# A change to a kernel

A Trainium2 kernel in raw Bass. Each change is traced through the code before it is run; then its result is given, and at the end why.

## The inputs

From the reference program:

~~~python
D_MODEL = 1024
BATCH = 1
SEQ = 256
DEPTH = 2
MLSTM_INNER = 2 * D_MODEL
MLSTM_HEADS = 4
MLSTM_HEAD_DIM = MLSTM_INNER // MLSTM_HEADS
MLSTM_CONV = 4
QKV_BLOCK = 4
MLSTM_CHUNK = 128
S5_GROUP = 16
S5_GROUPS = D_MODEL // S5_GROUP
S5_STATE = 64
S5_CHUNK = 128
DT_MIN = 0.001
DT_MAX = 0.1
D_FF = 2816
N_EXPERTS = 8
TOP_K = 2
N_EVEN = (DEPTH + 1) // 2
N_ODD = DEPTH // 2
DEEPNORM_ALPHA = (2 * DEPTH) ** 0.25
DEEPNORM_BETA = (8 * DEPTH) ** -0.25
LN_EPS = 1e-5
GRID_W = 64
CTX_LEN = 256
N_MIXERS = 3
EPS = 1e-6
ROPE_BASE = 10000.0
Q_BLOCK = 128
N_MOD = 6
MLA_HEADS = 8
MLA_NOPE = 128
MLA_ROPE = 64
MLA_V = 128
MLA_Q_RANK = 384
MLA_KV_RANK = 256
HG_HEADS = 8
HG_DK = D_MODEL // HG_HEADS
HG_DV = D_MODEL // HG_HEADS
HG_CHUNK = 64
DF_HEADS = 8
DF_DQK = D_MODEL // (2 * DF_HEADS)
DF_DV = 2 * DF_DQK
D_FF_2 = -(-(8 * D_MODEL) // (3 * 256)) * 256
N_MLA = (DEPTH + N_MIXERS - 1) // N_MIXERS
N_HG = (DEPTH + N_MIXERS - 2) // N_MIXERS
N_DF = DEPTH // N_MIXERS
def setup_inputs(seed=0):
    out = dict(first_inputs(seed))
    for name, value in second_inputs(seed + 1).items():
        if name != "x":
            out[name + "_2"] = value
    return out
def setup_inputs(seed=0):
    import zlib
    import numpy as np
    out = dict(_drawn_inputs(seed))
    spreads = {}
    factors = {'ada_b': 3.279,
     'ln_mix_g': 2.729,
     'ln_mix_b': 2.83,
     'ln_ffn_g': 2.924,
     'ln_ffn_b': 2.824,
     'mlstm_conv_b': 6.962,
     'mlstm_norm_w': 8.0,
     'mlstm_skip': 8.0,
     's5_lambda_re': 64.0,
     's5_lambda_im': 40.512,
     's5_b_re': 64.0,
     's5_b_im': 64.0,
     's5_c_re': 46.016,
     's5_c_im': 64.0,
     's5_log_dt': 55.424,
     's5_b_glu': 6.132,
     'norm1_w_2': 7.053,
     'norm2_w_2': 6.452,
     'mla_q_norm_w_2': 8.0,
     'mla_kv_norm_w_2': 8.0,
     'mla_qn_w_2': 8.0,
     'mla_qr_w_2': 8.0,
     'mla_kn_w_2': 8.0,
     'mla_kr_w_2': 8.0,
     'hg_o_norm_w_2': 27.082}
    for name, (base, spread) in spreads.items():
        noise = np.random.default_rng([zlib.crc32(name.encode()), seed]).standard_normal(out[name].shape)
        drawn = base * np.exp(spread * noise) if base else spread * noise
        out[name] = jnp.asarray(drawn.astype(out[name].dtype))
    for name, factor in factors.items():
        out[name] = (out[name] * factor).astype(out[name].dtype)
    return out
~~~

## The kernel

This version passes the check below. Parts that the changes do not touch are left out, as marked.

~~~python
from contextlib import ExitStack
import numpy as np
import concourse.bass as bass
from concourse import mybir
P = 128
F32 = mybir.dt.float32
ALU = mybir.AluOpType
ACT = mybir.ActivationFunctionType
AX = mybir.AxisListType
D = 1024
T = 256
DC = D // P
LN_EPS = 1e-5
RMS_EPS = 1e-6
ALPHA = 4 ** 0.25
DI = 2 * D
IC = DI // P
NH = 4
DH = DI // NH
HC = DH // P
CONV = 4
FF = 2816
FC = FF // P
FSTEPS = FC // 2
NE = 8
SLOTS = 96
QUADS = NE * FC // 4
SG, SP_, SH = 64, 64, 16
SL = T
NPAIR = SG // 2
SB = SL // 2
NUNIT = NPAIR // 2
AH = 8
NOPE, ROPE = 128, 64
QR, KVR = 384, 256
ATT_SCALE = (NOPE + ROPE) ** -0.5
RING = 6
SLOT = 2048
NB = 4
BANK = 512
LEVELS = [1, 2, 4, 8, 16, 32, 64]
ADA_STEPS = {"a": 4, "b": 20, "c": 18}
ADA_BATCH = {"a": 32, "b": 32, "c": 14}
LAYER_STEPS = 12
ADA_COUNT = {"a": 1, "b": 2, "c": 3}
ADA_AT = {"a": 0, "b": 16, "c": 0}
EARLY_Z = 2
GAP_STEPS, GAP_FIRST = 2, 18
def shape_constants():
    p = np.arange(P)
    parts = {}
    def put(name, a):
        full = np.zeros((P, a.shape[1]), np.float32)
        full[: a.shape[0]] = a
        parts[name] = full
    put("ident", np.eye(P))
# ... lines 57 to 66 stand in the diff
    col = np.tile(np.arange(64, dtype=np.float32), rows)
    inv = np.power(np.float32(10000.0), -np.arange(0, 32, 2, dtype=np.float32) / np.float32(32)).astype(np.float32)
    ar, ac = row[:, None] * inv, col[:, None] * inv
    ang = np.concatenate([ar, ar, ac, ac], axis=-1).astype(np.float32)
    put("rope_cos", np.tile(np.cos(ang).T, (2, 1)))
    put("rope_sin", np.tile(np.sin(ang).T, (2, 1)))
    rot = np.zeros((ROPE, ROPE), np.float32)
    for i in range(16):
        rot[i, 16 + i] = -1
        rot[16 + i, i] = 1
        rot[32 + i, 48 + i] = -1
        rot[48 + i, 32 + i] = 1
    put("rotT", np.kron(np.eye(2, dtype=np.float32), rot.T))
    masks = [np.eye(P, dtype=bool)]
    for b in LEVELS:
        same = p[:, None] // (2 * b) == p[None] // (2 * b)
        masks.append(same & (p[:, None] // b != p[None] // b))
    put("levels", np.concatenate(masks, 1).astype(np.float32))
    put("earlier", (p[:, None] < p[None]).astype(np.float32))
    put("slots", np.tile(p[None] + 1, (P, 1)))
    where, at = {}, 0
    for name, a in parts.items():
        where[name] = (at, at + a.shape[1])
        at += a.shape[1]
    return np.concatenate(list(parts.values()), 1).astype(np.float32), where
def reserve(counts):
    first, n = {}, 0
    for name, k in counts:
        first[name] = n
        n += k
    first["end"] = n
    return first
def chunk_at(q, g):
    return divmod(4 * q + g, FC)
def two_experts(q):
    return chunk_at(q, 0)[0] != chunk_at(q, 3)[0]
def ended_by(q):
    return [e for e in range(NE) if (FC * (e + 1) - 1) // 4 == q]
def expert_tiles():
    order, late = [], None
    for q in range(QUADS + 1):
        if q < QUADS:
            order.append(("gate_up", q, 0))
            if late is not None:
                order.append(("down", late, 1))
                late = None
# ... lines 113 to 157 left out
UNDER_INPUT, FIRST_INPUT = 10, 6
TILES = [("ada_a", 8), ("m_in0", FIRST_INPUT)]
for _s in range(UNDER_INPUT):
    TILES += [(f"ada_b{_s}", 2), (f"m_in{FIRST_INPUT + _s}", 1)]
TILES += [(f"ada_b{UNDER_INPUT}", 20), ("m_out", 8), ("ffn0", 3 * FSTEPS), ("ada_c", 28), ("glu", 8), ("ada_r", 8),
         ("moe", 3 * FSTEPS * NE), ("ada_gap0", 4), ("mla_in", 3), ("mla_uq", 4), ("mla_ukv", 2), ("mla_o", 4),
         ("ada_gap1", 4), ("ffn2", 34), ("ada_gap2", 4), ("hg_z", 8), ("hg_q", 4), ("hg_i", 4), ("hg_g", 4), ("hg_o", 4),
         ("ffn3", 34)]
JOBS = [("params", 1), ("xT", 4), ("late_params", 4), ("m_in", 8 + EARLY_Z), ("m_fold", 4), ("m_z", 8 - EARLY_Z), ("m_qk", 16), ("m_fsel", 1),
        ("m_v", 8), ("m_cT", 1), ("m_rows", NH), ("m_head", 4 * NH),
        ("m_out", 4), ("ln0", 4), ("ffn0", 2 * FSTEPS - 2), ("s_bT", 8), ("ffn0_last", 2), ("s_cT", 4), ("ln1", 4),
        ("s_direct", 1), ("s_pair", NPAIR), ("glu", 8), ("ln2", 4), ("router", 1), ("u_tok", 4), ("places", 1), ("ctxT", 4), ("ln3", 4), ("rms0", 3),
        ("mla_seq", len(MLA_SEQ) - AH // 2), ("mla_o", 8), ("rms1", 3),
        ("rms2", 3), ("hg_q", 4), ("hg_i", 8), ("hg_g0", 1),
        ("hg_g1", 1), ("hg_wk", 8), ("hg_g2", 1), ("hg_state", 4), ("hg_g3", 1), ("hg_sums", 1), ("hg_spread", 4), ("hg_o", 4), ("rms3", 3)]
def build_program(nc, w, const, out):
    _, cols = shape_constants()
    tile_of, job_of = reserve(TILES), reserve(JOBS)
    with ExitStack() as ctx:
        signals = {}
        def S(name):
            if name not in signals:
                signals[name] = ctx.enter_context(nc.semaphore(name))
            return signals[name]
        def sb(name, shape, scope=ctx):
            return scope.enter_context(nc.sbuf_tensor(name, shape, F32))
        loaded = [S(f"slot_loaded{i}") for i in range(RING)]
        tile_begun = S("tile_begun")
        bank_full = [S(f"bank_full{i}") for i in range(NB)]
        bank_out = [S(f"bank_out{i}") for i in range(NB)]
        psum = ctx.enter_context(nc.psum_tensor("psum", [P, 8, BANK], F32))
        ring = sb("ring", [P, RING, SLOT])
        cst = sb("cst", [P, const.shape[1] - 2 * P])
        par = sb("par", [P, 5 * P])
        xT = sb("xT", [P, DC, T])
        mod = sb("mod", [P, 4, 48, 2])
        mod1 = sb("mod1", [P, 4, 48, 2])
        csil = sb("csil", [P, DC, 2])
        csil_gap = sb("csil_gap", [P, DC, 2 * (2 * GAP_STEPS - 1)])
        small = sb("small", [P, 64])
        stat = sb("stat", [P, 2, T])
        zeros = sb("zeros", [P, P])
        router_w = sb("router_w", [P, DC, NE])
        one = sb("one", [P, 3])
        ln_eps, rms_eps = one[:, 1:2], one[:, 2:3]
        inverse_std = small[:, 8:12]
        ln_affine = small[:, 24:56].rearrange("p (i c) -> p i c", c=DC)
        def c_(name):
# ... lines 206 to 211 stand in the diff
            return base if it is None else it * inc + base
        more_loads = {tile_of["moe"] + n: 3 if two_experts(q) else 1
                      for n, (kind, q, _) in enumerate(EXPERT_TILES) if kind == "gate_up"}
        more_loads[tile_of["mla_in"] + 2] = 1
        more_loads.update({tile_of["mla_uq"] + i: 3 for i in range(4)})
        def wait_tile(pe, t, it=None, per=0):
            more = sum(n for m, n in more_loads.items() if m <= t and m % RING == t % RING)
            pe.wait_ge(loaded[t % RING], val(16 * (t // RING + 1 + more), it, 16 * (per // RING)))
        def wait_free(pe, j, it=None, per=0):
            if it is not None or j // NB > 0:
                pe.wait_ge(bank_out[j % NB], val(j // NB, it, per // NB))
        def wait_full(eng, j, it=None, per=0):
            eng.wait_ge(bank_full[j % NB], val(j // NB + 1, it, per // NB))
        def full(ins, j):
            ins.then_inc(bank_full[j % NB], 1)
        def out_of(ins, j):
            ins.then_inc(bank_out[j % NB], 1)
        def wait_out(eng, j, it=None, per=0):
            eng.wait_ge(bank_out[j % NB], val(j // NB + 1, it, per // NB))
        def bank(j):
            return psum[:, j % NB, :]
        def repeat(eng, n, g, body):
            whole = n // g
            if whole >= 2:
                with eng.Fori(0, whole) as it:
                    for j in range(g):
                        body(it, j)
                rest = whole * g
            else:
                rest = 0
            for j in range(rest, n):
                body(None, j)
        def after_two(eng, n, g, body):
            whole = (n - 2) // g
            with eng.Fori(0, whole) as it:
                for j in range(g):
                    body(it, 2 + j)
            for j in range(2 + whole * g, n):
                body(None, j)
        def step_of(it, j, g):
            return j if it is None else it * g + j
        def ada_rows(stage, b):
            return min(ADA_BATCH[stage], ADA_STEPS[stage] - b * ADA_BATCH[stage])
        def in_job(j):
            return job_of["m_in"] + j if j < 8 + EARLY_Z else job_of["m_z"] + j - 8 - EARLY_Z
        def step_job(name, i):
# ... lines 258 to 272 left out
        def rows_of(name, ap, width=P):
            nonlocal n_rows
            k = ap.shape[0]
# ... lines 276 to 370 left out
        def ada_tile(stage, s):
            if stage == "b":
                return tile_of[f"ada_b{s}"] if s < UNDER_INPUT else tile_of[f"ada_b{UNDER_INPUT}"] + 2 * (s - UNDER_INPUT)
# ... lines 374 to 502 left out
        def span(tensor, offset, dims):
            return bass.AP(tensor, offset, [[tensor.shape[1] * tensor.shape[2] * tensor.shape[3], P]] + dims)
# ... lines 505 to 564 left out
        def _(sp):
            def load(t, width, shape, src, it=None, per=0):
# ... lines 567 to 569 left out
                for pattern, dims in shape:
# ... lines 571 to 610 left out
            def stage_mlstm():
# ... lines 612 to 615 left out
                for j in range(16):
                    load_cols(in_tile(j), w["mlstm_w_in"][0], 256 * j, 256)
                    if FIRST_INPUT - 1 <= j < FIRST_INPUT - 1 + UNDER_INPUT:
# ... lines 619 to 628 left out
                for s in range(UNDER_INPUT, ADA_STEPS["b"]):
# ... lines 630 to 636 left out
            def stage_s5():
                sp.dma_start(order_[:], const[:, cst.shape[1]:].rearrange("p (i s) -> p i s", i=2)
# ... lines 639 to 749 left out
        def _(pe):
# ... lines 751 to 769 left out
            def turn(j, srcs, rows=P):
                wait_free(pe, j)
                for i, src in enumerate(srcs):
                    n = src.shape[0]
# ... lines 774 to 776 left out
            def ada_step(stage, s, n):
                if s == 0:
                    pe.wait_ge(S("csil_ready" if n == 1 else "csil_two_ready"), 1)
                for half in range(2):
                    ada_half(stage, s, n, half)
# ... lines 782 to 905 left out
            def stage_prep():
                pe.wait_ge(S("const_in"), 16)
# ... lines 908 to 913 left out
            def stage_ada0():
                for i in range(ADA_STEPS["a"]):
                    ada_step("a", i, 1)
# ... lines 917 to 920 left out
            def gate_weights():
                pe.wait_ge(S("lanes_ready"), 1)
                pe.wait_ge(S("mlstm_small_in"), 128)
                for o in range(4):
                    j = job_of["m_fold"] + o
                    wait_free(pe, j)
                    full(pe.matmul(bank(j)[:, 0:6 * IC * NH], lanes[:, o], wgates.rearrange("p c g -> p (c g)"),
                                   start=True, stop=True), j)
            def stage_mlstm():
                for j in range(16):
                    mm_pair(in_tile(j), in_job(j), lambda k: act_in[:, k],
                            before=(lambda k: pe.wait_ge(S("mlstm_in_ready"), k + 1)) if j == 0 else None)
                    if FIRST_INPUT - 1 <= j < FIRST_INPUT - 1 + UNDER_INPUT:
                        ada_step("b", j - FIRST_INPUT + 1, 1)
                    if j == 7 + EARLY_Z:
                        gate_weights()
                pe.wait_ge(S("block_diag_ready"), 2)
                pe.wait_ge(S("gate_fold_ready"), 1)
                pe.matmul(psum[:, GATES, 0:T], zeros[:], cst[:, 0:T], start=True, stop=False, skip_group_check=True)
                for c in range(IC):
                    j = job_of["m_qk"] + c
                    pe.wait_ge(S("conv_ready"), c + 1)
                    wait_free(pe, j)
                    full(pe.matmul(bank(j)[:, 0:T], bd[:, 0, c], xc[:, c], start=True, stop=True), j)
                    if c % 4 == 3:
                        for src, i in ((xc, 0), (xm, 2)):
                            for k in range(c - 3, c + 1):
                                g = 32 * (k % 4)
                                last = pe.matmul(psum[g:g + 2 * NH, GATES, 0:T], gate_w[:, i // 2, k],
                                                 src[:, k, 4 * (i // 2):4 * (i // 2) + T],
                                                 start=False, stop=c == IC - 1 and i == 2, skip_group_check=True)
                        if c == IC - 1:
                            last.then_inc(S("gates_full"), 1)
                ada_step("b", UNDER_INPUT, 1)
                j = job_of["m_fsel"]
                wait_free(pe, j)
                pe.wait_ge(S("gate_sums_ready"), 1)
                for i in range(2):
                    last = pe.matmul(bank(j)[0:NH, i * T:(i + 1) * T], c_("pick")[:, i * NH:(i + 1) * NH], gate_rows[:, 0],
                                     start=True, stop=True)
                full(last, j)
                for g in range(8):
                    a, c0 = g // 4, 4 * (g % 4)
                    j = job_of["m_v"] + g
                    wait_free(pe, j)
                    for c in range(4):
# ... lines 967 to 974 stand in the diff
                for a in range(2):
                    last = pe.matmul(bank(j)[:, a * NH:(a + 1) * NH], gate_rows[0:NH, 4, a * P:(a + 1) * P],
                                     ident[0:NH, 0:NH], start=True, stop=True)
                full(last, j)
                for h in range(NH):
                    j = job_of["m_rows"] + h
                    wait_free(pe, j)
                    full(pe.matmul(bank(j), ident[0:NH, h:h + 1].broadcast_to([NH, P]),
                                   gate_rows[0:NH, 5:7].rearrange("p a t -> p (a t)"), start=True, stop=True), j)
                def head_var(h):
                    pe.wait_ge(S("h_sq_ready"), h + 1)
                    for k in range(HC):
                        last = pe.matmul(psum[:, VAR, 0:T], ones, hsq[:, k], start=k == 0, stop=k == HC - 1)
                    last.then_inc(S("h_var_full"), 1)
                wait_out(pe, job_of["m_qk"] + IC - 1)
                for h in range(NH):
                    j = job_of["m_head"] + 4 * h
                    wait_free(pe, j)
                    for s in range(2):
                        for c in range(HC):
# ... lines 995 to 1001 stand in the diff
                    for g in range(2):
                        wait_free(pe, j + 2 + g)
                        for e in range(2):
                            for s in range(2):
                                at = h * DH + (2 * g + e) * P
                                last = pe.matmul(bank(j + 2 + g)[:, e * T:(e + 1) * T], vbuf[:, s, at:at + P],
                                                 scor[:, h % 2, s], start=s == 0, stop=s == 1)
# ... lines 1009 to 1016 stand in the diff
                    for g in range(4):
                        t, j = tile_of["m_out"] + 4 * half + g, job_of["m_out"] + g
                        wait_tile(pe, t)
                        if half == 0:
                            wait_free(pe, j)
                        for n in range(2):
                            for k in range(8):
                                last = pe.matmul(bank(j)[:, n * T:(n + 1) * T],
                                                 ring[:, t % RING, k * 256 + n * P:k * 256 + (n + 1) * P],
                                                 hT[:, 8 * half + k], start=half == 0 and n == 0 and k == 0,
                                                 stop=half == 1 and k == 7, skip_group_check=True)
                                if n == 0 and k == 0:
                                    last.then_inc(tile_begun, 1)
                        if half == 1:
                            full(last, j)
                        elif g == 1:
                            head_var(NH - 1)
                layer_norm(0, lambda g: wait_out(pe, job_of["m_out"] + g))
            def stage_ffn0():
                def turn_b_or_c(which):
                    if which == 0:
                        pe.wait_ge(S("bpad_ready"), 1)
                        for g in range(8):
                            pad = (bpad, abpad)[g // 4]
                            turn(job_of["s_bT"] + g, [pad[:, g // 2 % 2, 4 * (g % 2) + i] for i in range(4)])
                    else:
                        pe.wait_ge(S("s5_in"), 9 * 16)
                        for g in range(4):
                            turn(job_of["s_cT"] + g, [ctok[:, g // 2, 4 * (g % 2) + i].rearrange("p d s -> p (d s)")
                                                      for i in range(4)])
                ffn("ffn0", FSTEPS, lambda k: pe.wait_ge(S("ffn0_in_ready"), k + 1), turn_b_or_c)
                layer_norm(1, lambda g: pe.wait_ge(S("ln_sum_ready"), g + 1), lambda: ada_step("c", 0, 2))
                ada_step("c", 1, 2)
            def stage_s5():
                wait_out(pe, job_of["s_bT"] + 7)
                def drive(b):
                    c, jobs = b // 2, unit_jobs(b)
                    for j in jobs:
                        wait_free(pe, j)
                    if b % 2 == 0:
                        pe.wait_ge(S("s5_u_ready"), c + 1)
                    for i in range(2):
                        for e, held in enumerate((abT, bT)):
                            for n in range(2):
                                r = 32 * (2 * (b % 2) + n)
                                last = pe.matmul(bank(jobs[n])[:, i * SB:(i + 1) * SB], held[r:r + 32, i, c],
# ... lines 1063 to 1101 left out
                for b in range(NUNIT):
                    if b + 2 < NUNIT:
                        drive(b + 2)
                    if b % 4 < 3:
                        ada_step("c", 2 + 3 * (b // 4) + b % 4, 2)
# ... lines 1107 to 1138 left out
            def stage_moe():
# ... lines 1140 to 1258 left out
                def all_tokens():
# ... lines 1260 to 1273 left out
                    for b in range(4):
                        pe.matmul(psum[:, NB + b, :], zeros[:], cst[:, 0:BANK],
# ... lines 1276 to 1314 left out
                def context_sums():
                    wait_free(pe, job_of["rms0"])
                    pe.wait_ge(S("ctx_sq_ready"), 1)
                    half_sums(job_of["rms0"], lambda c: rms_sq[:, c, T:T2], T, T2)
                layer_norm(3, lambda g: pe.wait_ge(S("ln_sum_ready"), 8 + g + 1), between=context_sums)
            def mm_wide(j, t, col0, src, kc, width, first, before=None):
                wait_free(pe, j)
                for k in range(kc):
                    if before is not None:
                        before(k)
                    at = k * width + col0
                    last = pe.matmul(bank(j), ring[:, t % RING, at:at + P], src(k), start=k == 0, stop=k == kc - 1)
                    if first and k == 0:
                        last.then_inc(tile_begun, 1)
                full(last, j)
            def rms2(i, src, n=4):
                j = job_of[f"rms{i}"]
                def squares_ready(c):
                    pe.wait_ge(S("rms_sq_ready"), 8 * i + c + 1)
                if i:
                    token_sums(j, lambda c: src[:, c], n, squares_ready)
                else:
                    for c in range(DC):
                        squares_ready(c)
                        g = 32 * (c % 4)
                        last = pe.matmul(bank(j)[g:g + 32, 0:T], ones[:, 0:32], src[:, c, 0:T], start=c < 4, stop=c >= 4,
                                         skip_group_check=True)
                    full(last, j)
                    columns_of_sums(j, n)
                if i < 3:
                    ada_gap(i)
                pe.wait_ge(S("rms_inverse_ready"), i + 1)
                spread_inverse(j + 2, n)
                if i < 3:
                    gap_columns(i)
            def both_ready(i):
                def wait(k):
                    pe.wait_ge(S("a2_lat_ready"), 8 * i + k + 1)
                    pe.wait_ge(S("a2_ctx_ready"), 8 * i + k + 1)
                return wait
            def stage_mla():
                rms2(0, rms_sq)
                for key in MLA_SEQ:
                    kind, m, c = key
                    name, h, n, rows, dst, weight, slots = item_of(m) if kind in "PS" else 7 * (None,)
                    if kind == "R":
# ... lines 1361 to 1366 stand in the diff
                                      ).then_inc(S("rope_full"), 1)
                        continue
                    j = mla_job[key]
                    if kind == "V":
                        t = tile_of["mla_ukv"] + m
                        wait_free(pe, j)
                        for k in range(2):
                            cols4 = ring[:, t % RING, k * 1024:(k + 1) * 1024].rearrange("p (h n) -> p h n", n=256)[:, :, P:]
                            last = pe.matmul(bank(j).rearrange("p (h n) -> p h n", n=P), ckv[:, k, c * P:(c + 1) * P],
                                             cols4, start=k == 0, stop=k == 1)
                        full(last, j)
                        continue
                    if kind == "S":
                        pe.wait_ge(S("nsq_ready"), m + 1)
                        wait_free(pe, j)
                        summed = halves_summed[:] if name in ("qr", "kr") else ones
                        for k in range(n):
                            last = pe.matmul(bank(j), summed, nsq[:, slots[k]], start=k == 0, stop=k == n - 1)
                        full(last, j)
                        continue
                    if name in ("cq", "ckv"):
                        n0 = c + {"cq": 0, "ckv": 3}[name]
                        t = tile_of["mla_in"] + n0 // 2
                        if n0 % 2 == 0:
                            wait_tile(pe, t)
                        mm_wide(j, t, P * (n0 % 2), lambda k: a2[:, k], DC, 256, n0 % 2 == 0,
                                both_ready(0) if n0 == 0 else None)
                    elif name == "kr":
                        t = tile_of["mla_in"] + 2
                        mm_wide(j, t, P, lambda k: a2[:, k], DC, 256, False)
                    elif name == "qn":
                        if h == 0:
                            pe.wait_ge(S("item_normed"), 1)
                        t = tile_of["mla_uq"] + h // 2
                        if h % 2 == 0:
                            wait_tile(pe, t)
                        mm_wide(j, t, P * (h % 2), lambda k: cq[:, k], 3, 384, h % 2 == 0)
                    elif name == "qr":
                        mm_wide(j, tile_of["mla_uq"] + h, 2 * P, lambda k: cq[:, k], 3, 384, False)
                    else:
                        if h == 0:
                            pe.wait_ge(S("item_normed"), 2)
                        t = tile_of["mla_ukv"] + h // 4
                        if h % 4 == 0:
                            wait_tile(pe, t)
                        mm_wide(j, t, 256 * (h % 4), lambda k: ckv[:, k], 2, 1024, h % 4 == 0)
# ... lines 1413 to 1736 left out
                        last = pe.transpose(psum[:, NB + g, i * P:(i + 1) * P], xT[:, c0 + i, a * P:(a + 1) * P], ident)
                    last.then_inc(S("out_turned"), 1)
            stage_prep()
            stage_ada0()
            stage_mlstm()
            stage_ffn0()
            stage_s5()
            stage_moe()
            stage_mla()
            stage_ffn2()
            stage_hg()
            stage_ffn3()
            stage_out()
        @block.scalar
        def _(act):
            def root(j, dst, src, n, eps):
                wait_full(act, j)
                out_of(act.activation(dst, src, ACT.Sqrt, bias=eps[0:dst.shape[0]], scale=1.0 / n), j)
            def sums_out(j, n):
                wait_full(act, j)
                out_of(act.activation(part_sums[:, 0:n * P], bank(j)[:, 0:n * P], ACT.Copy), j)
            def layer_norm(i):
                for g in range(4):
                    act.wait_ge(S("ln_centred"), 4 * i + g + 1)
                    act.activation(sqr[:, 2 * g:2 * g + 2], res[:, 2 * g:2 * g + 2], ACT.Square).then_inc(S("ln_sq_ready"), 1)
                j = job_of[f"ln{i}"] + 2
                sums_out(j - 1, 2)
                root(j, inverse_std[:, 0:2], bank(j)[:, 0:2], D, ln_eps)
            def mod_rows_out(stage, b=0):
                act.wait_ge(S("ada_full"), ADA_COUNT[stage] + b)
                act.activation(mod_rows, psum[:, 6, :], ACT.Copy).then_inc(S("mod_rows_out"), 1)
            def silu_steps(name, steps, between=None, before_last=None):
                sil = ffn_bufs[name][1]
                def body(it, i):
                    j = step_job(name, i)
                    wait_full(act, j, it, 4)
                    if it is not None or i >= 2:
                        wait_out(act, step_job(name, i - 2) + 1, it, 4)
                    out_of(act.activation(sil[:, i % 2].rearrange("p a t -> p (a t)"), bank(j), ACT.Silu), j)
                body(None, 0)
                body(None, 1)
                if between is not None:
                    between()
                after_two(act, steps - 1, 2, body)
                if before_last is not None:
# ... lines 1782 to 1788 stand in the diff
                for i, name in enumerate(("c_2", "c_ctx_2")):
# ... lines 1790 to 1795 stand in the diff
                for i in range(16):
                    j = in_job(i)
                    wait_full(act, j)
                    src = bank(j).rearrange("p (a t) -> p a t", a=2)
                    if i < 8:
                        out_of(act.activation(xm[:, 2 * i:2 * i + 2, 4:4 + T], src, ACT.Copy), j)
                    else:
                        out_of(act.activation(zs[:, 2 * i - 16:2 * i - 14], src, ACT.Silu), j)
                for c in range(IC):
                    act.wait_ge(S("conv_sum_ready"), c + 1)
                    act.activation(xc[:, c], xc[:, c], ACT.Silu, bias=col("mlstm_conv_b", c)).then_inc(S("conv_ready"), 1)
                    if c >= 2:
                        j = job_of["m_qk"] + c - 2
                        wait_full(act, j)
                        out_of(act.activation(qk[:, c - 2, 0], bank(j)[:, 0:T], ACT.Copy), j)
                for c in range(IC - 2, IC):
                    j = job_of["m_qk"] + c
                    wait_full(act, j)
                    out_of(act.activation(qk[:, c, 0], bank(j)[:, 0:T], ACT.Copy), j)
                wait_out(act, job_of["m_fsel"])
                act.activation(gate_rows[0:NH, 2], gate_rows[0:NH, 2], ACT.Exp)
                act.drain()
                act.wait_ge(S("eps_ready"), 1)
                act.activation(gate_rows[0:NH, 2], gate_rows[0:NH, 2], ACT.Ln, bias=one[0:NH, 0:1]).then_inc(S("ln_f_ready"), 1)
                for g in range(8):
                    j, s, h = job_of["m_v"] + g, g // 4, g % 4
                    wait_full(act, j)
                    out_of(act.activation(vbuf[:, s, h * DH:(h + 1) * DH], bank(j), ACT.Copy, accum_out=v_sums[:, s, h:h + 1]), j)
                act.wait_ge(S("m_sum_ready"), 1)
                act.activation(gate_rows[0:NH, 6], gate_rows[0:NH, 6], ACT.Exp, scale=-1.0).then_inc(S("gate_rows_ready"), 1)
                for h in range(NH):
                    for s in range(2):
                        act.wait_ge(S("decay_sum_ready"), 2 * h + s + 1)
                        act.activation(decay[:, s], decay[:, s], ACT.Exp, bias=cT[:, s, h:h + 1]).then_inc(S("decay_ready"), 1)
                    if h:
                        head_squares(h - 1)
                        head_root(h - 1)
                mod_rows_out("b")
                head_squares(NH - 1)
                head_root(NH - 1)
                layer_norm(0)
            def head_squares(h):
                wait_out(act, job_of["m_head"] + 4 * h + 3)
                act.activation(hsq, hT[:, h * HC:(h + 1) * HC], ACT.Square).then_inc(S("h_sq_ready"), 1)
            def head_root(h):
                act.wait_ge(S("h_var_full"), h + 1)
                act.activation(h_rstd[:, h % 2], psum[:, VAR, 0:T], ACT.Sqrt, bias=ln_eps, scale=1.0 / DH
                               ).then_inc(S("h_root_ready"), 1)
# ... lines 1844 to 2160 left out
        def _(dve):
# ... lines 2162 to 2286 left out
                dve.tensor_tensor(gate_w[:, 0], gate_fold[:, 0, 0:IC], gate_fold[:, 0, IC:2 * IC], ALU.add)
                dve.tensor_copy(gate_w[:, 1], gate_fold[:, 0, 2 * IC:3 * IC]).then_inc(S("gate_fold_ready"), 1)
            def stage_ada0():
                for g in range(4):
                    params_out(job_of["late_params"] + g, 1 + g)
                ada("a", 0, 0, 0, 4)
            def stage_mlstm():
                modulate(0, 0, "mlstm_in_ready")
                block_diagonals()
                for c in range(IC):
                    wait_out(dve, in_job(c // 2))
                    dve.tensor_scalar(xc[:, c], xm[:, c, 1:1 + T], col("conv_w", c), None, ALU.mult)
                    for k in range(1, CONV):
                        dve.drain()
                        last = dve.scalar_tensor_tensor(xc[:, c], xm[:, c, 1 + k:1 + k + T], col("conv_w", k * IC + c),
                                                        xc[:, c], ALU.mult, ALU.add)
                    last.then_inc(S("conv_sum_ready"), 1)
                fold_gates()
                dve.wait_ge(S("gates_full"), 1)
                g = gate_rows
                dve.tensor_scalar(g[:, 0], psum[:, GATES, 0:T], col("b_gates"), None, ALU.add
                                  ).then_inc(S("gate_sums_ready"), 1)
                j = job_of["m_fsel"]
                wait_full(dve, j)
                f = bank(j)[0:NH, T:2 * T]
                dve.tensor_copy(g[0:NH, 0], bank(j)[0:NH, 0:T])
                dve.tensor_scalar(g[0:NH, 1], f, 0.0, None, ALU.min)
                dve.drain()
                out_of(dve.scalar_tensor_tensor(g[0:NH, 2], g[0:NH, 1], 2.0, f, ALU.mult, ALU.subtract), j)
                dve.memset(g[0:NH, 7], 1.0)
                dve.wait_ge(S("ln_f_ready"), 1)
                dve.tensor_tensor(g[0:NH, 1], g[0:NH, 1], g[0:NH, 2], ALU.subtract)
                dve.drain()
                dve.tensor_tensor_scan(g[0:NH, 3], g[0:NH, 7], g[0:NH, 1], 0.0, ALU.mult, ALU.add)
                dve.drain()
                dve.tensor_tensor(g[0:NH, 4], g[0:NH, 0], g[0:NH, 3], ALU.subtract)
                dve.drain()
                dve.tensor_tensor_scan(g[0:NH, 5], g[0:NH, 4], g[0:NH, 4], 0.0, ALU.max, ALU.max)
                dve.drain()
                dve.tensor_tensor(g[0:NH, 6], g[0:NH, 3], g[0:NH, 5], ALU.add)
                dve.tensor_scalar(g[0:NH, 5], g[0:NH, 5], -1.0, None, ALU.mult).then_inc(S("m_sum_ready"), 1)
                j = job_of["m_cT"]
                wait_full(dve, j)
                out_of(dve.tensor_copy(cT, bank(j)[:, 0:2 * NH].rearrange("p (s h) -> p s h", s=2)), j)
                wait_out(dve, job_of["m_qk"] + IC - 1)
                for h in range(NH):
# ... lines 2333 to 2338 stand in the diff
                        dve.tensor_tensor(decay[:, s], nm[:, h, 0], causal[:, s], ALU.add).then_inc(S("decay_sum_ready"), 1)
                def centre_values(h):
                    for s in range(2):
                        v = vbuf[:, s, h * DH:(h + 1) * DH]
                        last = dve.tensor_scalar(v, v, v_sums[:, s, h:h + 1], None, ALU.add)
                    last.then_inc(S("v_centred"), 1)
                def head_scale(h):
                    hh, rstd = hT[:, h * HC:(h + 1) * HC], h_rstd[:, h % 2:h % 2 + 1]
                    dve.wait_ge(S("h_root_ready"), h + 1)
                    dve.reciprocal(rstd, rstd)
                    dve.drain()
                    dve.tensor_tensor(hh, hh, rstd.broadcast_to([P, HC, T]), ALU.mult)
                    dve.wait_ge(S("skip_ready"), h + 1)
                    dve.drain()
                    dve.tensor_tensor(hh, hh, zs[:, h * HC:(h + 1) * HC], ALU.mult).then_inc(S("h_scaled"), 1)
                wait_out(dve, job_of["m_v"] + 7)
                dve.tensor_scalar(v_sums, v_sums, -1.0 / DH, None, ALU.mult)
                dve.drain()
                decays(0)
                centre_values(0)
                for h in range(NH):
                    j = job_of["m_head"] + 4 * h
                    dve.wait_ge(S("decay_ready"), 2 * h + 2)
                    wait_full(dve, j)
                    out_of(dve.scalar_tensor_tensor(scor[:, h % 2], bank(j).rearrange("p (s t) -> p s t", s=2), DH ** -0.5,
                                                  decay[:], ALU.mult, ALU.mult), j)
                    wait_full(dve, j + 1)
                    dve.tensor_tensor(recip_[:, 0], bank(j + 1)[:, 0:T], nm[:, h, 1], ALU.max)
                    dve.drain()
                    out_of(dve.scalar_tensor_tensor(recip_[:, 0], bank(j + 1)[:, 0:T], -1.0, recip_[:, 0],
                                                    ALU.mult, ALU.max), j + 1)
                    dve.drain()
                    dve.reciprocal(recip_[:, 1], recip_[:, 0])
                    dve.drain()
                    for g in range(2):
                        wait_full(dve, j + 2 + g)
                        out_of(dve.tensor_tensor(hT[:, h * HC + 2 * g:h * HC + 2 * g + 2],
                                               bank(j + 2 + g).rearrange("p (a t) -> p a t", a=2),
                                               recip_[:, 1:2].broadcast_to([P, 2, T]), ALU.mult), j + 2 + g)
                    if h + 1 < NH:
                        decays(h + 1)
                        centre_values(h + 1)
                    if h:
                        head_scale(h - 1)
                ada("b", 0, 16, 0, 8)
                ada("b", 1, 0, 8, 12)
# ... lines 2385 to 2395 left out
            def s5_parameters():
# ... lines 2397 to 2408 left out
                step_s(kk, th, 1 / (2 * np.pi), magic, ALU.mult, ALU.add)
                step_s(kk, kk, magic, None, ALU.subtract)
                c1 = 6.28125
                c2 = float(np.float32(round((2 * np.pi - c1) * 2 ** 21) / 2 ** 21))
                c3 = 2 * np.pi - c1 - c2
# ... lines 2414 to 2416 left out
                pi = float(np.nextafter(np.float32(np.pi), np.float32(0)))
# ... lines 2418 to 2788 left out
            def stage_hg():
# ... lines 2790 to 2871 left out
                for lev in range(1, N_LEV):
                    b = LEVELS[lev - 1] if lev < N_LEV - 1 else P
                    shape = [P, AH, T // (2 * b), b]
                    f_lo, f_hi = lo_half(f, b)[:, :, :, 0:1], hi_half(f, b)[:, :, :, 0:1]
                    if lev < N_LEV - 1:
                        dve.wait_ge(S("ek_ready"), lev + 1)
                        dve.tensor_tensor(lo_half(k, b), lo_half(k, b), f_hi.broadcast_to(shape), ALU.mult
                                          ).then_inc(S("kf_ready"), 1)
                    dve.wait_ge(S("att_full"), 4 * lev + 4)
                    dve.tensor_tensor(hi_half(qf, b), hi_half(qf, b), f_lo.broadcast_to(shape), ALU.mult
# ... lines 2882 to 2979 left out
        def _(pool):
            def bc(v, n):
                return v[:, :, None].broadcast_to([P, v.shape[1], n])
# ... lines 2983 to 2985 left out
            pool.wait_ge(S("mlstm_in_ready"), DC)
# ... lines 2987 to 3021 left out
            def double(to, n, tmp):
                er, ei = to[0][:, :, 0:n], to[1][:, :, 0:n]
                fr, fi = (a[:, :, n - 1:n].broadcast_to([P, a.shape[1], n]) for a in to[0:2])
# ... lines 3025 to 3037 left out
            parity = c_("parity")[:, None, :].broadcast_to([P, DC, P])
            for i in range(2):
                pool.tensor_tensor(cmT[:, i], cmT[:, i], parity, ALU.mult)
# ... lines 3041 to 3135 left out
            for lev in range(1, N_LEV):
                b = LEVELS[lev - 1] if lev < N_LEV - 1 else P
                shape = [P, AH, T // (2 * b), b]
                f_lo, f_hi = lo_half(f, b)[:, :, :, 0:1], hi_half(f, b)[:, :, :, 0:1]
                if lev < N_LEV - 1:
                    pool.wait_ge(S("ek_ready"), lev + 1)
                    pool.drain()
                    pool.tensor_tensor(hi_half(k, b), hi_half(k, b), f_lo.broadcast_to(shape), ALU.mult
# ... lines 3144 to 3146 left out
                pool.tensor_tensor(lo_half(qb, b), lo_half(qb, b), f_hi.broadcast_to(shape), ALU.mult
# ... lines 3148 to 3163 left out
def kernel(**inputs):
# ... lines 3165 to 3168 left out
    for name, a in inputs.items():
        if name.startswith("df_"):
            continue
        a = np.ascontiguousarray(a)
        arrays[f"in_{name}"] = a
        w[name] = nc.dram_tensor(f"in_{name}", a.shape, mybir.dt.from_np(a.dtype), kind="ExternalInput").ap()
    table, _ = shape_constants()
    arrays["shape_constants"] = table
    const = nc.dram_tensor("shape_constants", table.shape, F32, kind="ExternalInput").ap()
    out = nc.dram_tensor("out", (1, T, D), F32, kind="ExternalOutput").ap()
    build_program(nc, w, const, out)
    r = run_bass_kernel_spmd(nc, [arrays], core_ids=[0])
    return r.results[0]["out"]
~~~

## The check

Each version is built for the chip and then run in the instruction-level simulator with its race detector on. The run must end, and the outputs must be finite and agree with the reference within bounds. A version can fail by a data race, a semaphore race, a deadlock, NaN or inf, wrong values, a read of memory that it has not written, or a refusal by the build. The simulator fills memory that was never written with NaN and refuses most reads of bytes that still belong to an earlier tile.

## Change 1, to the kernel above

~~~diff
--- before.py
+++ after.py
@@ -57,10 +57,10 @@
     put("ones", np.ones((P, P)))
     put("block4", (p[:, None] // 4 == np.arange(32)[None]).astype(np.float32))
     s = p[:, None, None] + P * np.arange(2)[None, :, None]
-    put("causal", np.where(s <= np.arange(T)[None, None], 0.0, -1e30).reshape(P, 2 * T))
     put("pick", (p[:, None] % 32 == np.arange(32)[None]).astype(np.float32))
     put("half", (p[:, None] // 64 == np.arange(2)[None]).astype(np.float32))
     put("parity", ((p[None] // SH) % 2 == p[:, None] // 64).astype(np.float32))
+    put("causal", np.where(s <= np.arange(T)[None, None], 0.0, -1e30).reshape(P, 2 * T))
     put("before", np.tile((np.arange(NE)[None] < np.arange(NE)[:, None]).reshape(1, -1), (P, 1)))
     rows = T // 64
     row = np.repeat(np.arange(rows, dtype=np.float32), 64)
@@ -206,6 +206,7 @@
             a, b = cols[name]
             return cst[:, a:b]
         ident, ones = c_("ident"), c_("ones")
+        EARLY_CST = cols["parity"][1]
         def c_one(n):
             return ones[:, 0:1].broadcast_to([P, n])
         def val(base, it, inc):
@@ -967,8 +968,7 @@
                         last = pe.matmul(bank(j)[:, c * P:(c + 1) * P], xm[:, c0 + c, 4 + a * P:4 + (a + 1) * P],
                                          bd[:, 2, c0 + c], start=True, stop=True)
                     full(last, j)
-                for i in range(4):
-                    ada_step("b", UNDER_INPUT + 1 + i, 1)
+                ada_step("b", UNDER_INPUT + 1, 1)
                 j = job_of["m_cT"]
                 wait_free(pe, j)
                 pe.wait_ge(S("gate_rows_ready"), 1)
@@ -995,7 +995,7 @@
                             last = pe.matmul(bank(j)[:, s * T:(s + 1) * T], xc[:, h * HC + c, s * P:(s + 1) * P],
                                              qk[:, h * HC + c, 0], start=c == 0, stop=c == HC - 1)
                     full(last, j)
-                    ada_step("b", UNDER_INPUT + 5 + h + (h > 0), 1)
+                    ada_step("b", UNDER_INPUT + 2 + 2 * h, 1)
                     wait_out(pe, j)
                     stats(j + 1, lambda s: scor[:, h % 2, s], 2)
                     pe.wait_ge(S("v_centred"), h + 1)
@@ -1009,8 +1009,7 @@
                         full(last, j + 2 + g)
                     if h:
                         head_var(h - 1)
-                    if h == 0:
-                        ada_step("b", UNDER_INPUT + 6, 1)
+                    ada_step("b", UNDER_INPUT + 3 + 2 * h, 1)
                 ada_columns("b", 0, 1)
                 for half in range(2):
                     pe.wait_ge(S("h_out_ready"), 2 * half + 2)
@@ -1361,6 +1360,7 @@
                         pe.wait_ge(S("item_normed"), (item_at("qr", m - 1) if m else item_at("kr", 0)) + 1)
                         if m == 0:
                             wait_free(pe, mla_job[key])
+                            pe.wait_ge(S("tables_in"), 16)
                             full(pe.matmul(bank(mla_job[key])[:, 0:T], c_("rotT"), turned_rope(m), start=True, stop=True), mla_job[key])
                         else:
                             pe.matmul(rope_bank(m), c_("rotT"), turned_rope(m), start=True, stop=True
@@ -1782,7 +1782,7 @@
                     before_last()
                 body(None, steps - 1)
             def stage_prep():
-                act.dma_start(cst[:], const[:, 0:cst.shape[1]]).then_inc(S("const_in"), 16)
+                act.dma_start(cst[:, 0:EARLY_CST], const[:, 0:EARLY_CST]).then_inc(S("const_in"), 16)
                 act.dma_start(xtok[:], w["x"][0].rearrange("(a p) d -> p a d", p=P)).then_inc(S("x_in"), 16)
                 wait_out(act, job_of["params"])
                 act.activation(csil_one[:, :, 31:32], col("c", 0, DC)[:, :, None], ACT.Silu).then_inc(S("csil_ready"), 1)
@@ -1790,6 +1790,8 @@
                     act.activation(csil[:, :, i], col(name, 0, DC), ACT.Silu)
                 for dst, src in prow_dmas[FIRST_PARAMS:]:
                     act.dma_start(dst, src).then_inc(S("late_params_in"), 16)
+                act.wait_ge(S("mlstm_in_ready"), 1)
+                act.dma_start(cst[:, EARLY_CST:], const[:, EARLY_CST:cst.shape[1]]).then_inc(S("tables_in"), 16)
             def stage_ada0():
                 mod_rows_out("a")
             def stage_mlstm():
@@ -2333,6 +2335,7 @@
                     j = job_of["m_rows"] + h
                     wait_full(dve, j)
                     out_of(dve.tensor_copy(nm[:, h], bank(j).rearrange("p (k t) -> p k t", k=2)), j)
+                dve.wait_ge(S("tables_in"), 16)
                 causal = c_("causal").rearrange("p (s t) -> p s t", s=2)
                 def decays(h):
                     for s in range(2):
~~~

### Trace

1. The diff, hunk by hunk.
 - `shape_constants`: `causal` moves from before `pick` to after `parity`, so column offsets in `const`/`cst` shift.
 - `EARLY_CST = cols["parity"][1]` is a new Python integer.
 - PE, after `m_v`: four `ada_step("b", ...)` calls become one.
 - PE, head loop: the step before `wait_out(pe, j)` becomes `UNDER_INPUT + 2 + 2 * h`.
 - PE, end of head loop: the `h == 0` step becomes `UNDER_INPUT + 3 + 2 * h` on every trip.
 - PE, `stage_mla`, first `R` item: a wait on `tables_in` ≥ 16.
 - ACT `stage_prep`: the constant DMA is cut to columns 0:EARLY_CST.
 - ACT `stage_prep`, end: `act.wait_ge(S("mlstm_in_ready"), 1)`, then a DMA of the remaining columns, incrementing `tables_in`.
 - DVE `stage_mlstm`: a wait on `tables_in` ≥ 16 before `decays`.

2. Column offsets. `ident` is 0:128, `ones` 128:256, `block4` 256:288, `pick` 288:320, `half` 320:322, `parity` 322:450. EARLY_CST is 450 and `causal` is 450:962. `where` is built from the same dict order that is concatenated, so `c_()` follows the move. `earlier` and `slots` (2 × 128 columns) are still last, so `const[:, cst.shape[1]:]` for `order_` is unchanged. `s` is not reassigned between its definition and the moved `put`. The two DMAs cover 0:450 and 450:cst.shape[1] with no gap.

3. Which reads fall past column 450? `causal`, `before`, `rope_cos`, `rope_sin`, `rotT` and `levels`, together with `cst[:, 0:BANK]` (0:512) in `all_tokens`. The `GATES` opener reads `cst[:, 0:T]`, 0:256, which is early. `all_tokens` touches 62 columns of `causal`; these hold 0 or -1e30, which times `zeros` stay finite zeros. It carries no printed wait on `tables_in`, but PE gets there only after `wait_ge(S("h_out_ready"), ...)` and later stages fed by DVE, and DVE has passed its own `tables_in` wait before the first `decays`. The causal read itself, in `decays`, follows `dve.wait_ge(S("tables_in"), 16)`. `rotT` has its own wait. A full 16 on a semaphore used by one DMA means all data has landed, as the DMA page of the Trainium skill states. The engines reading `before`, `rope_cos` and `levels` are in left-out lines; those uses belong to later stages.

4. Ada step numbers. Stage "b" has 20 steps. Under input: j = 5..14 gives 0..9. Then `UNDER_INPUT` = 10. The line after `m_v` gives 11. Head loop: h=0 gives 12 and 13, h=1 gives 14 and 15, h=3 gives 18 and 19. Each of 0..19 appears once, in order. The old code gave 11..14, then 15 and 16 at h=0, then 17, 18, 19. The `ada_b10` tile group is loaded by SP in order of s, and PE consumes it in that same order. `ada_columns("b", 0, 1)` still follows step 19. Nothing breaks here.

5. Do the moved steps upset `VAR`? `head_var(h - 1)` issues its four matmuls as one closed group and increments `h_var_full` before the following `ada_step`. It needs `h_sq_ready` ≥ h, from ACT `head_squares(h - 1)`, which needs the hT banks of head h-1 released by DVE. None of that needs an ada step issued later on PE. ACT `mod_rows_out("b")` comes after `head_root(2)`, whose `head_var(2)` is issued at h=3 ahead of step 19. That chain goes forward.

6. The new ACT wait. Who increments `mlstm_in_ready`? On the printed lines it is `modulate(0, 0, "mlstm_in_ready")`, the first call of DVE's `stage_mlstm`. PE uses it as `k + 1` for `act_in[:, k]`, and Pool waits for `DC`, so it counts the eight modulated input chunks. Can the first of these be produced while ACT stands at the end of `stage_prep`?

7. Follow DVE backwards. Its `stage_ada0` precedes `stage_mlstm` and ends with `ada("a", 0, 0, 0, 4)`. Stage "a" has 4 steps, mod chunks 0 to 15: two groups of eight for the first modulation. `modulate` needs them, and DVE's queue is strict FIFO in any case. The body of `ada` is left out; for its result it needs the stage "a" values.

8. Follow those values. PE `stage_ada0` runs `ada_step("a", i, 1)` for i = 0..3, which feeds the rows in PSUM bank 6. `mod_rows_out` on ACT waits for `ada_full` ≥ 1 and then does `act.activation(mod_rows, psum[:, 6, :], ACT.Copy).then_inc(S("mod_rows_out"), 1)`. PE cannot read PSUM (the TensorE page of the Trainium skill gives it only a write port there), so turning rows into the per-partition columns of `mod` requires this SBUF copy. The name `ada_columns`, called for "b" after its steps, is that turn; the call for "a" lies in left-out lines 917 to 920.

9. Where is that ACT copy issued? `def stage_ada0(): mod_rows_out("a")`, the stage after `stage_prep`. ACT's call list is left out; the definitions stand in the order prep, ada0, mlstm, which is PE's printed call order. With that order, ACT's stream reads: late parameter DMAs, wait `mlstm_in_ready` ≥ 1, table DMA, then `mod_rows_out("a")`. The wait holds everything behind it on ACT.

10. The circle: ACT waits for `mlstm_in_ready`. DVE `modulate` comes after `ada("a")`, which needs the stage "a" columns. Those need `mod_rows`, which the blocked ACT copies. Every count is 0 and stays 0: `mod_rows_out` = 0, `mlstm_in_ready` = 0, `tables_in` = 0. Could an earlier increment open it? The only printed increments come from that `modulate`. Could the Pool engine help? It waits for `mlstm_in_ready` ≥ 8 itself.

11. The late parameter DMAs stand before the new wait, so DVE's `params_out` for `late_params` can still go through. DVE therefore reaches `ada("a", ...)` and stops there, and PE stops at the stage "a" columns or at `mlstm_in_ready` for its first `mm_pair`.

12. Weighing. Constant offsets, ada ordering and `tables_in` coverage hold on the printed lines. The ACT wait placed before `mod_rows_out("a")` closes a dependency cycle at the kernel's start on every schedule, before any late table is read. What stays unseen is the body of `ada`, the stage "a" column call and ACT's call list, yet the data path leaves little room for another arrangement. The forecast is a hang.

Verdict before the run: it deadlocks (chance of passing: 5 in 100).

### Result

The version deadlocked.

~~~text
DeadlockException: Deadlock detected!
simulate(): machine quiescent with 27 timeline(s) still parked — deadlock:
  core 0 I-1468: parked on SemWait { wait: SyncWait { sync_type: semaphore, id: 127, ant_name: Some("mod_rows_out"), wait_mode: sem_ge_imm, wait_value: Some(1), wait_reg: None }, receive_overhead_ns: 29 }
  core 0 I-19692: parked on SemWait { wait: SyncWait { sync_type: semaphore, id: 129, ant_name: Some("mlstm_in_ready"), wait_mode: sem_ge_imm, wait_value: Some(1), wait_reg: None }, receive_overhead_ns: 4 }
  core 0 I-21523: parked on SemWait { wait: SyncWait { sync_type: semaphore, id: 128, ant_name: Some("mods_full"), wait_mode: sem_ge_imm, wait_value: Some(1), wait_reg: None }, receive_overhead_ns: 7 }
  core 0 I-24586: parked on SemWait { wait: SyncWait { sync_type: semaphore, id: 129, ant_name: Some("mlstm_in_ready"), wait_mode: sem_ge_imm, wait_value: Some(8), wait_reg: None }, receive_overhead_ns: 35 }
[cut]
~~~

## Trying a fix

Steps 9 and 10 found this fault. The parked waits on "mod_rows_out" for 1 and "mlstm_in_ready" for 1 are that circle's, "mods_full" for 1 likely the column hand-over between them. ACT must copy stage "a" rows before its own wait; the printed message is cut.

~~~diff
--- before.py
+++ after.py
@@ -1791,8 +1791,8 @@
                 for dst, src in prow_dmas[FIRST_PARAMS:]:
                     act.dma_start(dst, src).then_inc(S("late_params_in"), 16)
+            def stage_ada0():
+                mod_rows_out("a")
                 act.wait_ge(S("mlstm_in_ready"), 1)
                 act.dma_start(cst[:, EARLY_CST:], const[:, EARLY_CST:cst.shape[1]]).then_inc(S("tables_in"), 16)
-            def stage_ada0():
-                mod_rows_out("a")
             def stage_mlstm():
                 for i in range(16):
~~~

ACT now issues mod_rows_out("a") before waiting, so PE and DVE can reach modulate. ACT's next stage first needs a full m_in bank, which itself needs "mlstm_in_ready", so the wait adds no circle there. The table DMA stays deferred and no count or space changes. The risk is a late-table reader in a left-out line not ordered after "tables_in", or a fault in the moved ada steps that the hang hid; both seem small. Chance of passing: 88 in 100.

The patched version passed the check.

The run confirms that, with ACT's wait and the table DMA behind `mod_rows_out("a")`, the program ends with right values; the patched version was not run on a chip. The patch cures the fault and keeps the deferral behind `mlstm_in_ready`, giving up no part of the change. That `mods_full` belongs to the column hand-over, and ACT's call order, rest on left-out lines. No other printed place needs mending.

## Why change 1 failed

The deciding rule comes from the code: an engine must not wait for a result that its own later instruction feeds. Before the change, `stage_prep` on ACT loaded all of `cst` with one DMA and held no wait on DVE's modulation, so the copy in `stage_ada0` was free to issue. A chip would hang too (not run), since the semaphores there form the same cycle.

The trace in hindsight. The forecast was right. Steps 9 and 10 decided it. They rested on ACT's left-out call order, on the body of `ada` and on the stage "a" column turn; the first run's parked waits agree with all three, and so does the pass of the patched version. Step 11 left open whether PE stops at the columns or at the first `mm_pair`; the parked wait for the copied rows is likely PE's, at the columns. Steps 2 and 4, on the table's columns and the ada "b" steps, hold as well.

To carry over. When a wait is added to an engine's in-order queue, list what that engine issues after the wait and check whether the awaited semaphore's producer depends on any of it.
